# Fused Strassen matmul and RMS norm: placement of the head transposes, and the order of evictions, row scaling and products at the end of the head phase

A Trainium2 kernel in Tile, reviewed for correctness before it was run.

## The reference

~~~python
import numpy as np
def setup_inputs():
    m, k, n = 2048, 2048, 2048
    return {
        "a": np.random.randn(m, k).astype(np.float32),
        "b": np.random.randn(k, n).astype(np.float32),
        "gamma": np.random.randn(n).astype(np.float32),
        "eps": np.float32(1e-5),
    }
def reference(a: np.ndarray, b: np.ndarray, gamma: np.ndarray, eps: np.float32) -> np.ndarray:
    x = np.matmul(a, b)
    rms = np.sqrt(np.mean(x ** 2, axis=-1, keepdims=True) + eps)
    return (gamma * x / rms).astype(np.float32)
import numpy as _np_drawn
_drawn = setup_inputs
def setup_inputs():
    _np_drawn.random.seed(86419146)
    return _drawn()
~~~

## The kernel before

This version passed the check below.

~~~python
from contextlib import ExitStack
import concourse.bass as bass
import concourse.tile as tile
from concourse import bass_utils, mybir
from concourse._compat import with_exitstack
from concourse.masks import make_identity
FP32 = mybir.dt.float32
BF16 = mybir.dt.bfloat16
FP16 = mybir.dt.float16
I32 = mybir.dt.int32
ACTF = mybir.ActivationFunctionType
ALU = mybir.AluOpType
@with_exitstack
def kernel_body(
    ctx: ExitStack,
    tc: tile.TileContext,
    a: bass.AP,
    b: bass.AP,
    gamma: bass.AP,
    eps: float,
    out: bass.AP,
):
    nc = tc.nc
    P = 128
    M, K = a.shape
    _, N = b.shape
    KT = K // P
    KP = KT // 2
    W2 = 2 * P
    MB = M // P
    CH = 512
    NCH = N // CH
    HALF = N // 2
    HB = 4
    NG = MB // 2
    G0 = HB // 2
    ctx.enter_context(tc.manual_schedule())
    consts = ctx.enter_context(tc.tile_pool(name="consts", bufs=1))
    a_pool = ctx.enter_context(tc.tile_pool(name="a_pool", bufs=2))
    sq_pool = ctx.enter_context(tc.tile_pool(name="sq_pool", bufs=1))
    stat_pool = ctx.enter_context(tc.tile_pool(name="stat_pool", bufs=4))
    msq_pool = ctx.enter_context(tc.tile_pool(name="msq_pool", bufs=8))
    ps_t = ctx.enter_context(tc.tile_pool(name="ps_t", bufs=1, space=bass.MemoryType.PSUM))
    ps_a = ctx.enter_context(tc.tile_pool(name="ps_a", bufs=7, space=bass.MemoryType.PSUM))
    inv_sqrt_n = 1.0 / float(N) ** 0.5
    early = consts.tile([P, 6 * 2048], BF16, name="early")
    head_at = consts.tile([P, KT, HB, P], BF16, name="head_at")
    raw = [[consts.tile([P, 2, HALF], BF16, name=f"b_{j}_{kp}") for kp in range(KP)]
           for j in range(2)]
    t_left = consts.tile([P, 3, KP, CH], BF16, name="t_left")
    t_right = early.rearrange("p (s k n) -> p s k n", s=3, k=KP)
    sums = [t_left, t_right]
    a0f = early[:, 0:2048].bitcast(FP32).rearrange("p (r k) -> p r k", r=HB)
    NAH = 6
    ah_slot = [early[:, 6144 + s * 1024:6144 + (s + 1) * 1024].rearrange("p (r k) -> p r k", r=HB)
               for s in range(NAH)]
    at_even = consts.tile([P, 2, KT, P], FP16, name="at_even")
    at_odd = (head_at.rearrange("p t r m -> p (t r m)").bitcast(FP16)
              [:, 0:2 * K].rearrange("p (b t m) -> p b t m", b=2, t=KT))
    x_slot = [consts.tile([P, HALF], FP32, name=f"x_{n}") for n in range(8)]
    spare = head_at.rearrange("p t r m -> p (t r m)")[:, K:2 * K].bitcast(FP32)
    spare = [spare[:, 0:CH], consts.tile([P, CH], FP32, name="t_first")]
    def a16_slot(mb):
        flat = head_at.rearrange("p t r m -> p (t r m)").bitcast(FP16)
        return flat[:, (2 + mb % 2) * K:(3 + mb % 2) * K]
    s_sum = {s: consts.tile([P, KP, P], FP16, name=f"s_{s}") for s in (1, 2, 5, 6, 7)}
    def at(mb):
        return (at_even, at_odd)[(mb // 2) % 2][:, mb % 2]
    for h, queue in enumerate((nc.sync, nc.scalar)):
        queue.dma_start(out=a0f[:, 2 * h:2 * h + 2, :],
                        in_=a[2 * h * P:(2 * h + 2) * P, 0:W2].rearrange("(r p) k -> p r k", p=P))
    def ah(kp):
        return ah_slot[(kp - 1) % NAH]
    def load_b(j, kp):
        for t in range(2):
            lo = kp * W2 + t * P
            nc.gpsimd.dma_start(out=raw[j][kp][:, t, :],
                                in_=b[lo:lo + P, j * HALF:(j + 1) * HALF])
    def load_head(kp):
        nc.gpsimd.dma_start(
            out=ah(kp),
            in_=a[0:HB * P, kp * W2:(kp + 1) * W2].rearrange("(r p) k -> p r k", p=P))
        load_b(0, kp)
    a32 = {}
    def load_half(mb, h):
        if h == 0:
            a32[mb] = a_pool.tile([P, K], FP32, name="a32")
        nc.gpsimd.dma_start(out=a32[mb][:, h * HALF:(h + 1) * HALF],
                            in_=a[mb * P:(mb + 1) * P, h * HALF:(h + 1) * HALF])
    def load_block(mb):
        a32[mb] = a_pool.tile([P, K], FP32, name="a32")
        nc.gpsimd.dma_start(out=a32[mb], in_=a[mb * P:(mb + 1) * P, :])
    pace = consts.tile([P, 1], FP32, name="pace")
    def wait_for(src):
        nc.gpsimd.tensor_copy(out=pace, in_=src)
    load_b(0, 0)
    identity_f = t_left[:, 2, KP - 1, 0:2 * P].bitcast(FP32)
    make_identity(nc, identity_f)
    load_head(1)
    for kp in range(2, 4):
        load_head(kp)
    warm = sq_pool.tile([P, 2 * CH], BF16, name="sq")
    nc.vector.memset(warm, 0.0)
    nc.vector.memset(pace, 1.0)
    nc.scalar.activation(out=pace, in_=pace, func=ACTF.Sqrt)
    identity = consts.tile([P, P], BF16, name="identity")
    nc.vector.tensor_copy(out=identity, in_=identity_f)
    identity_h = consts.tile([P, P], FP16, name="identity_h")
    nc.vector.tensor_copy(out=identity_h, in_=identity_f)
    warm_bank = ps_a.tile([P, CH], FP32, name="acc")
    for _ in range(8):
        nc.tensor.matmul(warm_bank, warm[:, 0:P], warm[:, 0:CH], start=True, stop=True)
    gamma_sb = consts.tile([P, N], FP32, name="gamma_sb")
    def transpose_first():
        bank = [ps_t.tile([P, CH], FP32, name="tbank"), ps_a.tile([P, CH], FP32, name="acc")]
        view = [b.rearrange("p (r m) -> p r m", r=HB) for b in bank]
        for t in range(2):
            for r in range(HB):
                nc.tensor.matmul(view[t][:, r, :], a0f[:, r, t * P:(t + 1) * P], identity_f,
                                 is_transpose=True, start=(r == 0), stop=(r == HB - 1))
        for t, copy in enumerate((nc.vector.tensor_copy, nc.scalar.copy)):
            for h in range(2):
                copy(out=head_at[:, t, 2 * h:2 * h + 2, :], in_=view[t][:, 2 * h:2 * h + 2, :])
    def transpose_head(kp):
        bank = ps_t.tile([P, CH], FP32, name="tbank")
        view = bank.bitcast(BF16).rearrange("p (t r m) -> p t r m", t=2, r=HB)
        for t in range(2):
            for r in range(HB):
                nc.tensor.matmul(
                    view[:, t, r, :], ah(kp)[:, r, t * P:(t + 1) * P], identity,
                    is_transpose=True,
                    start=(t == 0 and r == 0), stop=(t == 1 and r == HB - 1),
                )
        nc.vector.tensor_copy(out=head_at[:, 2 * kp:2 * kp + 2, :, :], in_=view)
    a16 = {}
    def transpose_half(mb, g, own_bank):
        if own_bank:
            bank = ps_t.tile([P, CH], FP32, name="tbank")
        else:
            bank = ps_a.tile([P, CH], FP32, name="acc")
        view = bank.bitcast(FP16).rearrange("p (g m) -> p g m", m=P)
        for n in range(8):
            kt = g * 8 + n
            nc.tensor.matmul(
                view[:, n, :], a16[mb][:, kt * P:(kt + 1) * P], identity_h,
                is_transpose=True, start=(n == 0), stop=(n == 7),
            )
        return view
    def take_transposed(mb, g, view, copy):
        copy(out=at(mb)[:, g * 8:(g + 1) * 8, :], in_=view)
    def transpose_dma(mb):
        nc.sync.dma_start_transpose(at(mb), a16[mb])
    msq = {}
    n_sq = {}
    def new_msq(mb):
        msq[mb] = msq_pool.tile([P, NCH + 1], FP32, name="msq")
        n_sq[mb] = 0
    for mb in range(HB):
        new_msq(mb)
        nc.gpsimd.memset(msq[mb][:, NCH - 1:NCH], 0.0)
        nc.gpsimd.memset(msq[mb][:, NCH:], float(eps))
    norm = {}
    factor = {}
    def row_norm(mb):
        n2 = stat_pool.tile([P, 2], FP32, name="n2")
        for h in range(2):
            junk = sq_pool.tile([P, 2 * CH], BF16, name="sq")
            nc.scalar.activation(out=junk, in_=a32[mb][:, h * HALF:(h + 1) * HALF],
                                 func=ACTF.Square, scale=2.0 ** -8, accum_out=n2[:, h:h + 1])
        norm[mb] = stat_pool.tile([P, 1], FP32, name="norm")
        nc.scalar.activation(out=norm[mb], in_=n2[:, 0:1], func=ACTF.Sqrt, bias=n2[:, 1:2],
                             scale=1.0)
    def row_factor(mb):
        s = stat_pool.tile([P, 1], FP32, name="s")
        nc.vector.tensor_scalar_max(out=s, in0=norm.pop(mb), scalar1=1e-18)
        nc.vector.reciprocal(out=s, in_=s)
        nc.vector.tensor_single_scalar(out=s.bitcast(I32), in_=s.bitcast(I32),
                                       scalar=0x7F800000, op=ALU.bitwise_and)
        new_msq(mb)
        nc.vector.tensor_scalar(out=msq[mb][:, NCH:], in0=s, scalar1=s, scalar2=float(eps),
                                op0=ALU.mult, op1=ALU.mult)
        factor[mb] = s
    def row_apply(mb):
        a16[mb] = a16_slot(mb)
        if mb < HB + 2:
            nc.vector.tensor_scalar_mul(out=a16[mb], in0=a32.pop(mb), scalar1=factor.pop(mb))
        else:
            nc.scalar.activation(out=a16[mb], in_=a32.pop(mb), func=ACTF.Copy,
                                 scale=factor.pop(mb))
    def quarter(g, r, c):
        if g < G0:
            return head_at[:, c::2, 2 * g + r, :]
        return at(2 * g + r)[:, c::2, :]
    def sum_of(g, s):
        return s_sum[s].bitcast(BF16) if g < G0 else s_sum[s]
    def a_sums(g, which, lo=0, hi=KP):
        a11, a12, a21, a22 = (quarter(g, r, c) for r in range(2) for c in range(2))
        terms = {1: (a11, a22, ALU.add), 2: (a21, a22, ALU.add), 5: (a11, a12, ALU.add),
                 6: (a21, a11, ALU.subtract), 7: (a12, a22, ALU.subtract)}
        for s in which:
            x, y, op = terms[s]
            nc.vector.tensor_tensor(out=sum_of(g, s)[:, lo:hi, :], in0=x[:, lo:hi, :],
                                    in1=y[:, lo:hi, :], op=op)
    def b_quarter(j, kp, r, c):
        return raw[j][kp][:, r, c * CH:(c + 1) * CH]
    def b_sums(j, kp):
        b11, b12, b21, b22 = (b_quarter(j, kp, r, c) for r in range(2) for c in range(2))
        for n, (x, y, op) in enumerate(((b11, b22, ALU.add), (b12, b22, ALU.subtract),
                                        (b21, b11, ALU.subtract))):
            nc.vector.tensor_tensor(out=sums[j][:, n, kp, :], in0=x, in1=y, op=op)
    def b_sums_in_place(j, kp):
        flat = raw[j][kp].rearrange("p t n -> p (t n)").rearrange("p (q n) -> p q n", q=4)
        nc.vector.tensor_tensor(out=flat[:, 1:3, :], in0=flat[:, 1:3, :], in1=flat[:, 0::3, :],
                                op=ALU.add)
    def product_matmul(g, j, m, bank, kp, start=True):
        lhsT = {3: quarter(g, 0, 0), 4: quarter(g, 1, 1)}[m] if m in (3, 4) else sum_of(g, m)
        rhs = {1: lambda: sums[j][:, 0, kp, :], 2: lambda: b_quarter(j, kp, 0, 0),
               3: lambda: sums[j][:, 1, kp, :], 4: lambda: sums[j][:, 2, kp, :],
               5: lambda: b_quarter(j, kp, 1, 1), 6: lambda: b_quarter(j, kp, 0, 1),
               7: lambda: b_quarter(j, kp, 1, 0)}[m]()
        nc.tensor.matmul(bank, lhsT[:, kp, :], rhs,
                         start=(start and kp == 0), stop=(kp == KP - 1),
                         skip_group_check=not start)
    def product(g, j, m, bank, start=True, within={}):
        for kp in range(KP):
            for work in within.get(kp, ()):
                work()
            product_matmul(g, j, m, bank, kp, start)
    x_half = {}
    n_x = [0]
    def square(mb, src):
        c = n_sq[mb]
        n_sq[mb] += 1
        sq = sq_pool.tile([P, 2 * CH], BF16, name="sq")
        nc.scalar.activation(out=sq[:, 0:CH], in_=src, func=ACTF.Square,
                             scale=inv_sqrt_n, accum_out=msq[mb][:, c:c + 1])
    def square_half(mb, h):
        c = n_sq[mb]
        n_sq[mb] += 1
        sq = sq_pool.tile([P, 2 * CH], BF16, name="sq")
        nc.scalar.activation(out=sq, in_=x_tile(mb, h), func=ACTF.Square,
                             scale=inv_sqrt_n, accum_out=msq[mb][:, c:c + 1])
    def x_tile(mb, h):
        if (mb, h) not in x_half:
            n = n_x[0]
            n_x[0] += 1
            if n < 8:
                slot = n
            else:
                g = n // 4
                slot = ((0, 4, 1, 5), (0, 1, 4, 5))[g // 2 % 2 == 0][n % 4] + 2 * (g % 2)
            x_half[mb, h] = x_slot[slot]
        return x_half[mb, h]
    def x_chunk(mb, c):
        return x_tile(mb, c // 2)[:, (c % 2) * CH:(c % 2 + 1) * CH]
    rms_of = {}
    def take_rms(mb):
        tot = stat_pool.tile([P, 1], FP32, name="tot")
        nc.vector.reduce_sum(out=tot, in_=msq.pop(mb), axis=mybir.AxisListType.X)
        rms_of[mb] = stat_pool.tile([P, 1], FP32, name="rms")
        nc.scalar.activation(out=rms_of[mb], in_=tot, func=ACTF.Sqrt)
    def inverse(rms):
        r = stat_pool.tile([P, 1], FP32, name="r")
        nc.vector.reciprocal(out=r, in_=rms)
        return r
    def inverse_rms(last, partial):
        rms = stat_pool.tile([P, 1], FP32, name="rms")
        nc.scalar.activation(out=rms, in_=last, func=ACTF.Sqrt, bias=partial, scale=1.0)
        return inverse(rms)
    def rows(mb, lo, hi):
        return out[mb * P:(mb + 1) * P, lo:hi]
    inverse_of = {}
    def scale(mb, order=(0, 1)):
        if mb not in inverse_of:
            if mb not in rms_of:
                take_rms(mb)
            inverse_of[mb] = inverse(rms_of.pop(mb))
        for h in order:
            x = x_half[mb, h]
            nc.vector.scalar_tensor_tensor(
                out=x, in0=x, scalar=inverse_of[mb], in1=gamma_sb[:, h * HALF:(h + 1) * HALF],
                op0=ALU.mult, op1=ALU.mult)
    def store(mb, order=(0, 1)):
        for h in order:
            nc.sync.dma_start(out=rows(mb, h * HALF, (h + 1) * HALF), in_=x_half.pop((mb, h)))
    def finish(mb, order=(0, 1)):
        for h in order:
            scale(mb, (h,))
            store(mb, (h,))
    def head_rhs(c, kt):
        return raw[c // 2][kt // 2][:, kt % 2, (c % 2) * CH:(c % 2 + 1) * CH]
    def head_matmul(bank, r, c, kt):
        nc.tensor.matmul(bank, head_at[:, kt, r, :], head_rhs(c, kt),
                         start=(kt == 0), stop=(kt == KT - 1))
    def new_bank():
        return ps_a.tile([P, CH], FP32, name="acc")
    later = [("b", kp) for kp in range(KP)] + [("a", n) for n in range(4)]
    def load_later(n):
        for _ in range(min(n, len(later))):
            kind, which = later.pop(0)
            load_b(1, which) if kind == "b" else load_half(HB + which // 2, which % 2)
    def stream(groups, kp, before=(), when=None):
        order = [(g, kt) for kt in (2 * kp, 2 * kp + 1) for g in groups]
        if kp == KP - 1 or (kp == 0 and not before):
            order.sort(key=lambda x: groups.index(x[0]))
        for n, (g, kt) in enumerate(order):
            if n == (when or len(groups)):
                for work in before:
                    work()
            if kt == 0:
                banks[g] = new_bank()
            head_matmul(banks[g], *g, kt)
    def stream_in_parts(g, kp):
        part = ps_t.tile([P, CH], FP32, name="tbank")
        for t in range(2):
            nc.tensor.matmul(part, head_at[:, 2 * kp + t, g[0], :], head_rhs(g[1], 2 * kp + t),
                             start=(t == 0), stop=(t == 1))
        x = x_chunk(*g)
        if kp == 0:
            nc.scalar.copy(out=x, in_=part)
        else:
            nc.vector.tensor_tensor(out=x, in0=part, in1=x, op=ALU.add)
    def evict(groups, on_vector):
        for n, g in enumerate(groups):
            copy = nc.vector.tensor_copy if n in on_vector else nc.scalar.copy
            copy(out=x_chunk(*g), in_=banks[g])
    PAIR = G0 - 1
    groups1 = [(r, c) for r in range(HB) for c in range(2)][:-1]
    last1 = (HB - 1, 1)
    banks = {}
    for r in range(HB):
        x_tile(r, 0)
    early_sums = {4: ((2,), 0, 6), 5: ((5,), 0, 7), 6: ((1,), 0, KP)}
    transpose_first()
    for kp in range(KP):
        if kp + 4 < KP:
            load_head(kp + 4)
        else:
            load_later(1)
        before = [lambda: transpose_head(kp + 1)] if kp + 1 < KP else []
        if kp in early_sums:
            before.append(lambda: a_sums(PAIR, *early_sums[kp]))
        stream(groups1, kp, before, len(groups1) + 5 if kp == 0 else None)
        if kp == KP - 1:
            evict(groups1, (1, 3, 5))
        stream_in_parts(last1, kp)
        if kp > 0:
            b_sums(0, kp - 1)
        if 0 < kp < KP - 2:
            b_sums_in_place(0, kp - 1)
    load_later(2)
    squares = groups1 + [last1]
    plain = [(r, c) for r in range(2) for c in (2, 3)]
    pair = {}
    def pair_matmul(m, kp):
        if kp == 0:
            pair[m] = new_bank()
        product_matmul(PAIR, 1, m, pair[m], kp)
    def stream_right(kp):
        def plain_matmuls(order):
            for g, kt in order:
                if kt == 0:
                    banks[g] = new_bank()
                head_matmul(banks[g], *g, kt)
        first, second = ([(g, 2 * kp + t) for g in plain] for t in range(2))
        if kp == 0:
            plain_matmuls(x for both in zip(first, second) for x in both)
            pair_matmul(2, kp)
            pair_matmul(5, kp)
            return
        if kp == KP - 1:
            pair_matmul(1, kp - 1)
        plain_matmuls(first)
        pair_matmul(2, kp)
        plain_matmuls(second)
        pair_matmul(5, kp)
        pair_matmul(1, kp if kp == KP - 1 else kp - 1)
    for kp in range(KP):
        load_later(1)
        b_sums(1, kp)
        stream_right(kp)
        square(squares[kp][0], x_chunk(*squares[kp]))
        if kp > 0:
            b_sums_in_place(1, kp - 1)
        if kp == 0:
            b_sums(0, KP - 1)
            b_sums_in_place(0, KP - 3)
        if kp == 1:
            b_sums_in_place(0, KP - 2)
            b_sums_in_place(0, KP - 1)
        if kp == 2:
            a_sums(PAIR, (2,), 6, KP)
            a_sums(PAIR, (5,), 7, KP)
        if kp in (3, 4):
            a_sums(PAIR, ((7, 6)[kp - 3],))
    nc.gpsimd.dma_start(out=gamma_sb, in_=gamma.partition_broadcast(P))
    load_block(HB + 2)
    load_block(HB + 3)
    r2, r3 = HB - 2, HB - 1
    for r in range(HB):
        x_tile(r, 1)
    x11, x12, x21, x22 = (x_chunk(r, c) for r in (r2, r3) for c in (2, 3))
    nc.scalar.copy(out=x22, in_=pair[2])
    nc.vector.tensor_tensor(out=x22, in0=pair[5], in1=x22, op=ALU.add)
    evict(plain, (2, 3))
    b_sums_in_place(1, KP - 1)
    product(PAIR, 1, 4, pair[2], start=False)
    row_norm(HB)
    row_norm(HB + 1)
    nc.vector.tensor_tensor(out=x22, in0=pair[1], in1=x22, op=ALU.subtract)
    row_factor(HB)
    product(PAIR, 1, 3, pair[5], start=False)
    row_apply(HB)
    nc.scalar.copy(out=x21, in_=pair[2])
    row_factor(HB + 1)
    row_apply(HB + 1)
    p7 = new_bank()
    turned = {}
    def turn(mb, g):
        turned[mb, g] = transpose_half(mb, g, g == 0)
    product(PAIR, 1, 7, p7, within={5: [lambda: turn(HB, 0)]})
    turn(HB, 1)
    for g in range(2):
        take_transposed(HB, g, turned[HB, g], nc.scalar.copy)
    nc.scalar.copy(out=x12, in_=pair[5])
    p6 = new_bank()
    product(PAIR, 1, 6, p6)
    a_sums(G0, (5,))
    for g in range(2):
        turn(HB + 1, g)
        take_transposed(HB + 1, g, turned[HB + 1, g], nc.vector.tensor_copy)
    square_half(0, 1)
    square_half(1, 1)
    take_rms(0)
    a_sums(G0, (2, 1))
    def pair_sums():
        nc.vector.tensor_tensor(out=x11, in0=x22, in1=x21, op=ALU.add)
        nc.vector.tensor_tensor(out=x22, in0=x22, in1=x12, op=ALU.add)
    def pair_ends():
        nc.vector.tensor_tensor(out=x11, in0=p7, in1=x11, op=ALU.add)
        nc.vector.tensor_tensor(out=x22, in0=p6, in1=x22, op=ALU.add)
    late = []
    def last_squares():
        while late:
            square(*late.pop(0))
    def group_half(g, j, hooks):
        ra, rb = 2 * g, 2 * g + 1
        c1, c2 = 2 * j, 2 * j + 1
        def at_hook(n):
            for work in hooks.get(n, ()):
                work()
        x11, x12, x21, x22 = (x_chunk(ra, c1), x_chunk(ra, c2), x_chunk(rb, c1), x_chunk(rb, c2))
        first = (g, j) == (G0, 0)
        c, t = spare if first else (x22, x22)
        at_hook(0)
        p2, p5 = new_bank(), new_bank()
        one, two = ((5, p5), (2, p2)) if first else ((2, p2), (5, p5))
        product(g, j, *one)
        nc.scalar.copy(out=c, in_=one[1])
        last_squares()
        at_hook(1)
        product(g, j, *two)
        nc.vector.tensor_tensor(out=t, in0=two[1], in1=c, op=ALU.add)
        at_hook(2)
        p1 = new_bank()
        product(g, j, 1, p1)
        nc.vector.tensor_tensor(out=t, in0=p1, in1=t, op=ALU.subtract)
        at_hook(3)
        product(g, j, 4, p2, start=False)
        nc.scalar.copy(out=x21, in_=p2)
        square(rb, x21)
        nc.vector.tensor_tensor(out=x11, in0=t, in1=x21, op=ALU.add)
        at_hook(4)
        product(g, j, 3, p5, start=False)
        nc.scalar.copy(out=x12, in_=p5)
        square(ra, x12)
        nc.vector.tensor_tensor(out=t, in0=t, in1=x12, op=ALU.add)
        at_hook(5)
        p7 = new_bank()
        product(g, j, 7, p7)
        nc.vector.tensor_tensor(out=x11, in0=p7, in1=x11, op=ALU.add)
        late.append((ra, x11))
        at_hook(6)
        p6 = new_bank()
        product(g, j, 6, p6)
        nc.vector.tensor_tensor(out=x22, in0=p6, in1=t, op=ALU.add)
        late.append((rb, x22))
        at_hook(7)
    def load_after(g, mb):
        wait_for(at(2 * g + 3)[:, KT - 1, 0:1] if g == G0 else x_chunk(2 * g + 1, 1)[:, 0:1])
        load_block(mb)
    def hooks_of(g, j):
        hooks = {n: [] for n in range(8)}
        nxt = 2 * g + 2
        def hook(n, work, *args):
            hooks[n].append(lambda: work(*args))
        def apply(mb):
            row_apply(mb)
            transpose_dma(mb)
        more = g + 1 < NG
        if j == 0:
            if g == G0:
                hook(0, finish, 0, (1,))
                hook(1, row_norm, nxt)
                hook(1, take_rms, 1)
                hook(2, row_factor, nxt)
                hook(2, finish, 0, (0,))
                hook(2, apply, nxt)
                hook(2, row_norm, nxt + 1)
                hook(2, a_sums, g, (7, 6))
                hook(2, finish, 1, (1, 0))
                hook(2, row_factor, nxt + 1)
                hook(2, pair_sums)
                hook(2, pair_ends)
                hook(4, apply, nxt + 1)
                hook(7, square_half, r2, 1)
            else:
                done = [2 * g - 2, 2 * g - 1]
                if g == G0 + 1:
                    done.insert(0, r3)
                else:
                    hook(1, row_norm, nxt)
                for mb in done:
                    hook(1, take_rms, mb)
                hook(2, row_factor, nxt)
                hook(2, apply, nxt)
                if g == G0 + 1:
                    hook(2, finish, r3)
                hook(2, row_norm, nxt + 1)
                hook(3, scale, 2 * g - 2)
                hook(3, row_factor, nxt + 1)
                hook(4, apply, nxt + 1)
                hook(4, store, 2 * g - 2)
        else:
            if g == G0:
                hook(1, take_rms, r2)
                hook(1, square_half, r3, 1)
                hook(2, finish, r2, (1, 0))
            else:
                hook(2, finish, 2 * g - 1)
            if more:
                hook(3, a_sums, g + 1, (2, 5, 1))
                hook(6, a_sums, g + 1, (7,))
                hook(7, a_sums, g + 1, (6,))
            if g + 2 < NG:
                hook(0, load_after, g, nxt + 2)
                if g == G0:
                    hook(2, wait_for, x_slot[HB + r2][:, 0:1])
                    hook(2, load_block, nxt + 3)
                    hook(5, row_norm, nxt + 2)
                else:
                    hook(0, load_block, nxt + 3)
        return hooks
    def last_group():
        g = NG - 1
        ra, rb = 2 * g, 2 * g + 1
        x11, x12, x21, x22 = ([x_chunk(mb, 2 * j + c) for j in range(2)]
                              for mb in (ra, rb) for c in range(2))
        xa, xb = x_tile(ra, 0), x_tile(rb, 0)
        gam = [gamma_sb[:, c * CH:(c + 1) * CH] for c in range(NCH)]
        gam_left = gamma_sb[:, 0:HALF]
        t = x22
        def partial(mb):
            m = msq[mb]
            part = stat_pool.tile([P, 1], FP32, name="part")
            nc.vector.tensor_scalar(out=part, in0=m[:, 0:1], scalar1=m[:, 1:2],
                                    scalar2=m[:, NCH:], op0=ALU.add, op1=ALU.add)
            return part
        def plus(part, mb, c):
            both = stat_pool.tile([P, 1], FP32, name="both")
            nc.vector.tensor_tensor(out=both, in0=part, in1=msq[mb][:, c:c + 1], op=ALU.add)
            return both
        def add(out, in0, in1, op=ALU.add):
            nc.vector.tensor_tensor(out=out, in0=in0, in1=in1, op=op)
        def scaled_gamma(x, src, r, gamma_of_x):
            nc.vector.scalar_tensor_tensor(out=x, in0=src, scalar=r, in1=gamma_of_x,
                                           op0=ALU.mult, op1=ALU.mult)
        def by_r(x, r):
            nc.scalar.activation(out=x, in_=x, func=ACTF.Copy, scale=r)
        p4 = []
        for j in range(2):
            p5, p1 = new_bank(), new_bank()
            p4.append(new_bank())
            product(g, j, 5, p5)
            nc.scalar.copy(out=t[j], in_=p5)
            last_squares()
            product(g, j, 1, p1)
            add(t[j], p1, t[j], ALU.subtract)
            if j == 0:
                finish(2 * g - 2)
            product(g, j, 4, p4[j])
            nc.scalar.copy(out=x21[j], in_=p4[j])
            add(x11[j], t[j], x21[j])
            if j == 0:
                finish(2 * g - 1)
            product(g, j, 3, p5, start=False)
            nc.scalar.copy(out=x12[j], in_=p5)
            square(ra, x12[j])
            add(t[j], x11[j], x12[j])
            p7 = new_bank()
            product(g, j, 7, p7)
            add(x11[j], p7, x11[j])
            square(ra, x11[j])
            if j == 0:
                product(g, j, 2, p4[j], start=False)
                nc.scalar.copy(out=x21[j], in_=p4[j])
                square(rb, x21[j])
                add(t[j], t[j], x21[j], ALU.subtract)
                pre_a = partial(ra)
                add(xa, xa, gam_left, ALU.mult)
                add(x21[j], x21[j], gam[0], ALU.mult)
        r_a = inverse_rms(msq[ra][:, NCH - 1:NCH], plus(pre_a, ra, 2))
        by_r(xa, r_a)
        nc.sync.dma_start(out=rows(ra, 0, HALF), in_=xa)
        p6 = new_bank()
        product(g, 0, 6, p6)
        add(x22[0], p6, t[0])
        square(rb, x22[0])
        nc.gpsimd.tensor_tensor(out=x22[0], in0=x22[0], in1=gam[1], op=ALU.mult)
        scaled_gamma(x_tile(ra, 1), x_tile(ra, 1), r_a, gamma_sb[:, HALF:])
        nc.sync.dma_start(out=rows(ra, HALF, N), in_=x_tile(ra, 1))
        product(g, 1, 2, p4[1], start=False)
        add(t[1], t[1], p4[1], ALU.subtract)
        square(rb, p4[1])
        pre_b = partial(rb)
        right = a_pool.tile([P, K], FP32, name="a32")[:, 0:HALF]
        half_sq = stat_pool.tile([P, 2], FP32, name="n2")
        halves = [slice(0, CH // 2), slice(CH // 2, CH)]
        p6 = [new_bank()[:, 0:CH // 2] for _ in halves]
        for bank, col in zip(p6, halves):
            for kp in range(KP):
                nc.tensor.matmul(bank, s_sum[6][:, kp, :], b_quarter(1, kp, 0, 1)[:, col],
                                 start=(kp == 0), stop=(kp == KP - 1))
        for h, col in enumerate(halves):
            add(x22[1][:, col], p6[h], t[1][:, col])
            nc.gpsimd.tensor_tensor(out=right[:, CH:][:, col], in0=x22[1][:, col],
                                    in1=gam[3][:, col], op=ALU.mult)
            sq = sq_pool.tile([P, 2 * CH], BF16, name="sq")
            nc.scalar.activation(out=sq[:, 0:CH // 2], in_=x22[1][:, col], func=ACTF.Square,
                                 scale=inv_sqrt_n, accum_out=half_sq[:, h:h + 1])
        part = stat_pool.tile([P, 1], FP32, name="part")
        nc.vector.tensor_scalar(out=part, in0=half_sq[:, 0:1], scalar1=pre_b,
                                scalar2=msq[rb][:, 2:3], op0=ALU.add, op1=ALU.add)
        add(right[:, 0:CH], p4[1], gam[2], ALU.mult)
        r_b = inverse_rms(half_sq[:, 1:2], part)
        by_r(right[:, 0:CH], r_b)
        nc.vector.tensor_scalar_mul(out=xb[:, 0:CH], in0=xb[:, 0:CH], scalar1=r_b)
        nc.sync.dma_start(out=rows(rb, 0, CH), in_=xb[:, 0:CH])
        nc.vector.tensor_scalar_mul(out=right[:, CH:], in0=right[:, CH:], scalar1=r_b)
        nc.sync.dma_start(out=rows(rb, HALF, N), in_=right)
        nc.vector.tensor_scalar_mul(out=xb[:, CH:], in0=xb[:, CH:], scalar1=r_b)
        nc.scalar.dma_start(out=rows(rb, CH, HALF), in_=xb[:, CH:])
    for g in range(G0, NG - 1):
        for j in range(2):
            group_half(g, j, hooks_of(g, j))
    last_group()
_INS = ['a', 'b', 'gamma', 'eps']
_OUTS = [((2048, 2048), 'float32')]
_NUMBERS = {'eps': 9.999999747378752e-06}
def kernel(**inputs):
    import numpy as _np
    import concourse.bacc as _bacc
    import concourse.tile as _tile
    from concourse import mybir as _mybir
    from concourse.bass_utils import run_bass_kernel_spmd as _run
    nc = _bacc.Bacc("TRN2", target_bir_lowering=False, num_devices=1)
    arrays, args = {}, []
    for name in _INS:
        if name in _NUMBERS:
            args.append(_NUMBERS[name])
            continue
        a = _np.ascontiguousarray(inputs[name])
        if a.dtype.kind in "iu":
            a = a.astype(_np.int64)
        arrays[f"in_{name}_dram"] = a
        args.append(nc.dram_tensor(f"in_{name}_dram", a.shape, _mybir.dt.from_np(a.dtype), kind="ExternalInput").ap())
    for i, (shape, dtype) in enumerate(_OUTS):
        dt = _mybir.dt.from_np(_np.dtype(dtype))
        args.append(nc.dram_tensor(f"out_{i}_dram", shape, dt, kind="ExternalOutput").ap())
    with _tile.TileContext(nc) as tc:
        kernel_body(tc, *args)
    r = _run(nc, [arrays], core_ids=[0])
    got = tuple(r.results[0][f"out_{i}_dram"] for i in range(len(_OUTS)))
    return got[0]
~~~

## The change

The change retunes the hand-written engine order around the first four row blocks. In the streaming loop, every trip now issues the next transposes three matmuls into the second half, so they trail their loads by a uniform distance. At the end of the head phase, three plain banks are evicted on VectorE and one on ScalarE. The row norms of blocks 4 and 5, and the scaling of block 4 to fp16, move ahead of the last Strassen products so that block 4 is ready earlier for its transposes.

~~~diff
--- before.py
+++ after.py
@@ -339,9 +339,9 @@
             load_later(1)
         before = [lambda: transpose_head(kp + 1)] if kp + 1 < KP else []
         if kp in early_sums:
             before.append(lambda: a_sums(PAIR, *early_sums[kp]))
-        stream(groups1, kp, before, len(groups1) + 5 if kp == 0 else None)
+        stream(groups1, kp, before, len(groups1) + 3)
         if kp == KP - 1:
             evict(groups1, (1, 3, 5))
         stream_in_parts(last1, kp)
         if kp > 0:
@@ -401,17 +401,18 @@
         x_tile(r, 1)
     x11, x12, x21, x22 = (x_chunk(r, c) for r in (r2, r3) for c in (2, 3))
     nc.scalar.copy(out=x22, in_=pair[2])
     nc.vector.tensor_tensor(out=x22, in0=pair[5], in1=x22, op=ALU.add)
-    evict(plain, (2, 3))
+    evict(plain[:3], (0, 1, 2))
+    row_norm(HB)
+    row_norm(HB + 1)
+    evict(plain[3:], ())
+    row_factor(HB)
+    row_apply(HB)
     b_sums_in_place(1, KP - 1)
     product(PAIR, 1, 4, pair[2], start=False)
-    row_norm(HB)
-    row_norm(HB + 1)
     nc.vector.tensor_tensor(out=x22, in0=pair[1], in1=x22, op=ALU.subtract)
-    row_factor(HB)
     product(PAIR, 1, 3, pair[5], start=False)
-    row_apply(HB)
     nc.scalar.copy(out=x21, in_=pair[2])
     row_factor(HB + 1)
     row_apply(HB + 1)
     p7 = new_bank()
~~~

## The check

The check is the build for the chip, then a run in the instruction-level simulator with its race detector on. The run must end, and the outputs must be finite and agree with the reference within bounds. The ways it can end:

A. it passes
B. a data race: two accesses to the same memory (SBUF, PSUM or DRAM) that nothing orders, a PSUM bank conflict among them
C. a semaphore race: a wait that different increments can meet, or an increment or clear that is not ordered with a wait and can change what the wait sees
D. deadlock or hang: instructions wait on each other for ever, whether the build finds the cycle, the simulator stops, or the run times out
E. NaN or inf turns up in an output or on the way
F. wrong values: finite, but they differ from the reference by more than the check allows
G. a read of memory that was never written or still holds another tile's data, or an access out of bounds
H. the build refuses the kernel: no space, an operand or instruction that the hardware rules do not allow, or a check of the builder such as low-precision accumulation
I. the chip stops the program with an error

## The review, before the run

**Least trusted place: `row_apply(HB)` now stands before `product(PAIR, 1, 4, ...)` and `product(PAIR, 1, 3, ...)`.**

`row_apply(4)` writes `a16_slot(4)`, which is no buffer of its own. It is `head_at` flattened, viewed as FP16, columns `(2 + mb % 2) * K` to `(3 + mb % 2) * K`, which is 4096 to 6143.

`head_at` is `[P, KT, HB, P]` = 16 × 4 × 128 = 8192 two-byte elements, and one `t` spans 512. The write therefore covers t = 8..11 for all four row blocks.

Who still reads those bytes:
- Products 1, 2, 5, 6 and 7 take copies from `s_sum`. For `PAIR` all of these are computed inside the `stream_right` loop or earlier, so they are safe.
- Products 3 and 4 read `head_at` directly, through `{3: quarter(g, 0, 0), 4: quarter(g, 1, 1)}`.
- With g = 1, m = 4 is `head_at[:, 1::2, 3, :]`. Trips kp = 4 and 5 use t = 9 and 11, both overwritten.
- m = 3 is `head_at[:, 0::2, 2, :]`. Trips kp = 4 and 5 use t = 8 and 10, both overwritten.

Before the change, `row_apply(HB)` followed product 3, so both products came first in program order. Now the write comes first. Tile orders PE behind VectorE as a read after a write, so there is no race. The order is enforced, but it is the wrong order. Both views belong to one `consts` tile whose bytes are written, so neither a released tile nor unwritten memory is read.

Values: block 4 rows have norm about 45, so `norm` is about 0.177, its reciprocal about 5.7, and the masked factor is 4. `a16` then holds about 4·randn in fp16, and PE reads those bits as bf16. The fp16 pattern of 4.0 (0x4400) reads as 512, and that of 16.0 (0x4C00) reads as 2^25.

No fp16 exponent here is 31, so no bf16 NaN or inf appears. Results reach roughly 1e9 and their squares roughly 1e18, which is finite in fp32.

The damage enters `x21` through `pair[2]` and `x12` through `pair[5]`. `pair_sums` then carries it into `x11` and `x22`. Columns 1024..2047 of row blocks 2 and 3 are garbage. Their inflated sum of squares also pushes the left half of those 256 rows towards zero.

**Other places checked**
- `stream(..., len(groups1) + 3)`: with 14 entries, n == 10 is reached on every trip. At kp = 7 `before` is empty. All seven banks are opened at n = 0..6 of trip 0.
- `tbank` has one slot. The order stays `transpose_head(kp + 1)`, its copy, then `stream_in_parts`, so there is no cycle.
- The `ah` ring has six slots. `load_head(kp + 4)` reuses the slot of head kp − 2, which was transposed three trips earlier. This is safe.
- `early_sums` still run after the transpose they need: at kp = 4, `0:6` needs t up to 11, which `transpose_head(5)` supplies.
- `evict(plain[:3], (0, 1, 2))` and `evict(plain[3:], ())` together cover all four banks once.
- `row_apply(HB + 1)` writes t = 12..15 and still follows product 3. This is safe.
- `a32` has two slots. `load_block(HB + 2)` waits for the last reader of block 4, which only comes earlier. What VectorE waits on there, ScalarE's norm included, comes earlier in code order, so there is no deadlock.
- The `start=False` products add to `pair[2]` and `pair[5]`, whose written bits remain set. The Trainium skill's PSUM page says such a matmul accumulates there. Their earlier readers precede them in order.
- `msq` and the `stat_pool` tags: same counts as before, and at most two norms are live.

Chances: A 3%, B 2%, C 1%, D 2%, E 2%, F 87%, G 2%, H 1%, I 0%.

Forecast: F.

## The result

The version gave wrong values.

~~~text
output 0 (2048, 2048): relative error 4.946e-01 (under 2e-2 is asked for); farthest at (379, 1869): 16.7686767578125 for -4.760427474975586
~~~

## Why

**The fault.** The line that causes it is `row_apply(HB)` in its new place, ahead of `product(PAIR, 1, 4, pair[2], start=False)` and `product(PAIR, 1, 3, pair[5], start=False)`. Before the change it stood after both.

**Why the place matters.** `row_apply(4)` writes `a16_slot(4)`, and that slot is part of `head_at`: `flat[:, (2 + mb % 2) * K:(3 + mb % 2) * K]`, two-byte elements 4096 to 6143. One `t` of `head_at` spans HB × P = 512 elements, so the write covers t = 8 to 11 for all four row blocks.

Products 3 and 4 take their stationary operand from `head_at` itself, through `quarter(g, 0, 0)` and `quarter(g, 1, 1)`. For `PAIR` (g = 1):
- Product 4 reads row block 3 at t = 1, 3, 5, ... Its trips kp = 4 and 5 use t = 9 and 11.
- Product 3 reads row block 2 at t = 0, 2, 4, ... Its trips kp = 4 and 5 use t = 8 and 10.

All four lie in the overwritten range. The other five products read `s_sum`, which was filled earlier.

**Order of events.** Dependencies follow the order of the code. The write now comes first, so those matmuls wait for VectorE and then read block 4. No access is unordered, so a race detector has nothing to report.

**Values.** PE reads the fp16 bits of about 4·randn as bf16. An fp16 8.0 (0x4800) reads as 2^17 and a 12.0 (0x4A00) as 2^21. Each output row sums 256 such entries in each product, so the sums dwarf a true x of about 45. Product 4 reaches `x21`, product 3 reaches `x12`, and `pair_sums` carries them into `x11` and `x22`. The sum of squares of the row grows with them. After division by the rms the right half is finite noise of ordinary size, and the left half is close to zero.

**The message.** Row 379 is row 123 of block 2, and column 1869 lies in chunk 3, which is `x12`. If the relative error is a ratio of norms, 256 of 2048 rows replaced by unrelated values of equal energy give sqrt(2 × 1/8) = 0.5. The tool says 4.946e-01.

**Repair.** None is shown. The smallest is to put `row_apply(HB)` back after `product(PAIR, 1, 3, pair[5], start=False)` (not run). By reading, it cures the fault, because the last direct readers of t = 8 to 11 then precede the write. A separate buffer for block 4's fp16 rows would also do, if SBUF has room (not run).

**Lines with no part in it, by reading.** The new argument `len(groups1) + 3` moves the transposes that fill `head_at` only within their streaming trip, which in code order still ends before products 3 and 4. The split of `evict(plain, ...)`, and the earlier `row_norm(HB)`, `row_norm(HB + 1)` and `row_factor(HB)` write nothing that products 3 or 4 read.

**Not settled.** Only the farthest element is printed, and the check's formula is not. No run separates the parts of the change. If the ratio-of-norms reading holds, the closeness to 0.5 leaves little room for damage in other rows, but does not exclude a small error there.

## On a chip

Yes: the bytes really are overwritten before the two products read them, in an order that the program itself enforces, so a chip would give wrong rows 256 to 511 with no error raised. This rests on the code; no run on a chip is shown.

## The review in hindsight

The review was right in letter and in cause. The deciding step was to ask where `a16_slot(4)` lives, turn it into t = 8..11 of `head_at`, and then list which of the seven products still read `head_at` directly instead of a copy in `s_sum`. The remark that the order "is enforced, but it is the wrong order" separated F from B, and the remark that the bytes are written and belong to one `consts` tile separated F from G.

The place it named fits the printed element: row 379 and column 1869 fall in row block 2, columns 1024..2047.

Its "roughly 1e9" is an upper figure. Most rows would get less, since the largest of 256 entries is usually below 16. Nothing hangs on it, because the rms divides the size out. It did not take the last step of estimating the error in the output, about 0.5 as a ratio of norms, which would have shown how large the error had to be.

## What to carry to other kernels

When a change moves a write earlier, resolve its destination through every view, bitcast and slot function to element ranges of the underlying buffer, and list each reader of that range that the write now overtakes. Automatic ordering of dependent accesses keeps whatever order the code states: a write moved ahead of a read of the old value turns that read into a properly synchronised read of the new value, which is no race, and here it showed as wrong numbers. Where some consumers read a staged copy and others read the original, as with `s_sum` and `quarter` here, check each consumer separately.
